# A change to a kernel

A Trainium2 kernel in raw Bass. Each change is traced through the code before it is run; then its result is given, and at the end why.

## The inputs

From the reference program:

~~~python
D_MODEL = 1024
BATCH = 1
SEQ = 128
DEPTH = 1
DEC_BATCH = 1
DEC_SEQ = 512
PAST_LEN = 256
GRID_W = 64
HEAD_DIM = 64
GROUP_W = D_MODEL // 4
D_MIX = 4 * GROUP_W
H_A = GROUP_W // HEAD_DIM
DK_A = HEAD_DIM
DV_A = HEAD_DIM
W_A = H_A * HEAD_DIM
H_B = GROUP_W // HEAD_DIM
DK_B = HEAD_DIM
DV_B = HEAD_DIM
W_B = H_B * HEAD_DIM
H_C = GROUP_W // HEAD_DIM
DK_C = HEAD_DIM
DV_C = HEAD_DIM
W_C = H_C * HEAD_DIM
W_D = GROUP_W
GDN_CONV = 5
HYENA_CONV = 3
HYENA_ORDER = 2
CHUNK = 64
HGRN_CHUNK = 16
POS_BANDS = 16
POS_DIM = 1 + 2 * POS_BANDS
FILTER_HIDDEN = 64
HYENA_TARGET = 1e-2
HYENA_FAST_DECAY = 0.3
HYENA_SLOW_DECAY = 1.5
N_EXPERTS = 64
TOP_K = 8
D_EXPERT = 128
D_SHARED = 128
ROUTED_SCALE = 2.5
EPS = 1e-6
IN_SIZES = (W_A, W_A, W_A, W_A, 2 * H_A, 2 * H_A,
            W_B, W_B, W_B, 2 * W_B,
            W_C, W_C, W_C, W_C, 2 * H_C, 2 * H_C,
            3 * W_D)
N_IN = 4 * W_A + 4 * H_A + 5 * W_B + 4 * W_C + 4 * H_C + 3 * W_D
~~~

The reference program's inputs, by name, type and shape:

~~~text
x_prompt: float32 [1, 128, 1024]
x_sample: float32 [1, 512, 1024]
c: float32 [1, 1024]
state_gdn: float32 [1, 1, 2, 4, 64, 64]
state_hgrn: float32 [1, 1, 2, 4, 64, 64]
state_mlstm_c: float32 [1, 1, 2, 4, 64, 64]
state_mlstm_n: float32 [1, 1, 2, 4, 64]
state_mlstm_m: float32 [1, 1, 2, 4]
c_ctx: float32 [1024]
norm1_g: float32 [1, 1024]
norm2_g: float32 [1, 1024]
w_mod: float32 [1, 1024, 6144]
b_mod: float32 [1, 6144]
w_in: float32 [1, 1024, 4128]
gdn_conv: float32 [1, 5, 768]
gdn_a_log: float32 [1, 2, 4]
gdn_dt_bias: float32 [1, 2, 4]
gdn_norm_g: float32 [1, 64]
hgrn_lb_logits: float32 [1, 2, 256]
hgrn_norm_g: float32 [1, 64]
mlstm_f_bias: float32 [1, 2, 4]
mlstm_norm_g: float32 [1, 64]
hyena_conv: float32 [1, 3, 768]
filt_w1: float32 [1, 33, 64]
filt_b1: float32 [1, 64]
filt_w2: float32 [1, 64, 64]
filt_b2: float32 [1, 64]
filt_w3: float32 [1, 64, 1024]
filt_freq: float32 [1, 64]
hyena_d: float32 [1, 2, 256]
w_out: float32 [1, 1024, 1024]
router_w: float32 [1, 1024, 64]
router_bias: float32 [1, 64]
exp_w_gate: float32 [1, 64, 1024, 128]
exp_w_up: float32 [1, 64, 1024, 128]
exp_w_down: float32 [1, 64, 128, 1024]
sh_w_gate: float32 [1, 1024, 128]
sh_w_up: float32 [1, 1024, 128]
sh_w_down: float32 [1, 128, 1024]
final_g: float32 [1024]
~~~

## The kernel

This version passes the check below. Parts that the changes do not touch are left out, as marked.

~~~python
import concourse.bass as bass
from concourse import mybir
from contextlib import ExitStack
import numpy as np
P = 128
D = 1024
KT = D // P
NT = 5
TOK = NT * P
SMP = 512
GW = 64
NE = 64
# ... lines 13 to 16 left out
SPILL = TOK * TOPK // P
WIDE, MIDDLE = 8, 48
WHOLE = MIDDLE - 2
SHARED = WIDE + (NE - MIDDLE - WIDE) // 2
STATIC = WHOLE + SHARED
COLS = STATIC + 2 + SPILL + NE - MIDDLE + 2
# ... lines 23 to 46 left out
    after = np.stack([row > col, row < col], 1)
# ... lines 48 to 97 left out
def rank_places():
    rows = np.zeros((P, 5))
    for r in range(NE):
        first = P if r < MIDDLE else P // 2
        both = first + P // 2 if r < WIDE else first
        if r < WHOLE:
            place = P * r
        elif r < MIDDLE:
            place = P * (STATIC + r - WHOLE)
        elif r >= NE - WIDE:
            place = P * (WHOLE + r - (NE - WIDE)) + P // 2
        else:
            place = P * (WHOLE + WIDE) + P // 2 * (r - MIDDLE)
        jump = P * (WHOLE + r) - first - place if r < WIDE else 0
        rows[r] = place + 1, first, both, jump, P * (STATIC + 2) - both - place - jump
# ... lines 113 to 117 left out
def trunk_program(nc, T):
# ... lines 119 to 128 left out
    with ctx:
# ... lines 130 to 139 left out
            def done(self, ins):
                self.n += 1
                ins.then_inc(self.sem, 1)
                self.eng.wait_ge(self.sem, self.n)
        PS = ctx.enter_context(nc.psum_tensor("PS", [P, 8, 512], F))
        cst = sb("cst", sum(CONST_W.values()))
# ... lines 146 to 153 left out
        after = at["after"].rearrange("p (d n) -> p d n", d=2)
        IDENT_W = CONST_W["ident"] + CONST_W["ones"]
        ARENA = 53200 - sum(CONST_W.values())
        arena = sb("arena", ARENA)
# ... lines 158 to 230 left out
        def outputs_before(g):
            return sum(1 for a, _ in OUTPUTS if a < g)
# ... lines 233 to 424 left out
        with nc.Block() as block:
            @block.sync
            def _(sp):
# ... lines 428 to 482 left out
                for n in range(3, len(GROUPS)):
                    free = outputs_before(n - 2)
                    while q < CHUNKS_BY.get(n, CHUNKS):
                        assert q < KT * (1 + sum(a < outputs_before(n) for a in SUM_AFTER))
# ... lines 487 to 564 left out
            def _(pe):
# ... lines 566 to 697 left out
                for n, (g, i) in enumerate(OUTPUTS):
# ... lines 699 to 754 left out
                    else:
                        src = hTp if name in ("ib", "fb") and i < 4 else hT
                        if src is hTp:
# ... lines 758 to 2013 left out
        (f_dft, f_h, f_hs, f_lag, f_sq, f_sum, f_nrm, f_ne, f_nr, f_rn, f_H, f_odd, f_Ht, f_row, f_h1, c_Z, c_odd, c_sd, c_pr, c_Y,
         c_pq, c_y, c_out, c_z1, c_tr, c_trt) = (sem("f_" + n) for n in
         "dft h hs lag sq sum nrm ne nr rn H odd Ht row h1 cZ codd csd cpr cY cpq cy cout cz1 ctr ctrt".split())
# ... lines 2017 to 2039 left out
        U = 4
# ... lines 2041 to 2057 left out
        iota, pair_less, slot_no = index[:, 0:P], index[:, P:P + PAIRS], index[:, P + PAIRS:P + PAIRS + 1]
        quarter_no = index[:, P + PAIRS + 1:P + PAIRS + 2]
        places = index[:, P + PAIRS + 2:P + PAIRS + 7]
        slot_of = index[:, P + PAIRS + 7:P + PAIRS + 7 + P]
        token_row, pair_row = kept(COLS).bitcast(U32), kept(COLS).bitcast(U32)
        quarter_row = kept(4 * COLS).bitcast(U32).rearrange("p (c g) -> p c g", g=4)
        block_expert = kept(P + 1)[0:1].bitcast(U32)
        token_col = [kept(1).bitcast(U32) for _ in range(2)]
        pair_col = [kept(1).bitcast(U32) for _ in range(2)]
        gate_of = kept(PAIRS).rearrange("p (t k) -> p t k", t=NT)
        D1 = kept(NT * NE).rearrange("p (t n) -> p t n", t=NT)
        d8 = kept(PAIRS).rearrange("p (t k) -> p t k", t=NT)
        taken = [r1_at + NT * NE]
        def scratch(words):
            taken[0] += words
            assert taken[0] <= r1_at + 8192
            return part(taken[0] - words, words)
        off = scratch((NT + 1) * NE).rearrange("p (t n) -> p t n", t=NT + 1)
        cum = [scratch(2 * NE) for _ in range(2)]
        biased = scratch(NT * NE).rearrange("p (t n) -> p t n", t=NT)
        top8, gsum = scratch(PAIRS).rearrange("p (t k) -> p t k", t=NT), scratch(NT)
        cmpb, ecol, ngf = scratch(NE), scratch(1), scratch(1)
        dest, hi, lo = scratch(PAIRS), scratch(PAIRS), scratch(PAIRS)
        at_slot = [scratch(TOPK * P).rearrange("p (k n) -> p k n", k=TOPK) for _ in range(2)]
        at_block = [scratch(TOPK * COLS).rearrange("p (k n) -> p k n", k=TOPK) for _ in range(2)]
        slots, halved, pair_at = scratch(COLS), scratch(COLS), scratch(COLS)
        sides = scratch(P)
        late = [scratch(NT * NE).rearrange("p (t n) -> p t n", t=NT) for _ in range(2)]
        far, falling, key, key_own, key_col, above, at_rank, expert_at, rank_col = (
            scratch(n) for n in (NE, NE, NE, NE, 1, NE, NE, NE, 1))
        placed, place_rows = (scratch(5 * NE).rearrange("p (i n) -> p i n", i=5) for _ in range(2))
        FIRST1, FIRST, BOTH, JUMP, SPILL1 = (place_rows[:, i, :] for i in range(5))
        spread_ident = [scratch(P).rearrange("p (a s) -> p a s", a=4) for _ in range(4)]
        xg = [part(r1_at + D * i, D).rearrange("p (g c) -> p g c", g=4) for i in range(U)]
        xT = [part(r1_at + U * D + D * i, D).rearrange("p (k n) -> p k n", k=KT) for i in range(2)]
        yb = [part(y_at + 1024 * i, 1024) for i in range(U)]
        gact = [part(r2_at + 4096 + P * i, P) for i in range(2)]
        hid = [part(r2_at + 4352 + P * i, P) for i in range(2)]
        mid = [part(r1_at + 6656 + P * i, P) for i in range(2)]
        chosen = part(r1_at + 6144, TOPK * NE).rearrange("p (k n) -> p k n", k=TOPK)
        weigh = [part(r2_at + 4608 + P * i, P) for i in range(12)] + [part(y_at + 4096 + P * i, P) for i in range(8)]
        GB = 14
        back = [part(r1_at + 1024 * i, 1024) for i in range(GB)]
        CHOICES = (0, 4, 1, 5, 2, 6, 3, 7)
        fjunk = part(r2_at + 12288, 1024)
        m_idx, m_cnt, m_off, m_hi, m_at, m_bl, m_tab, m_ecol, m_erow, m_exp, m_tok = (
            sem("m_" + n) for n in "idx cnt off hi at bl tab ecol erow exp tok".split())
        f_own, g_pe, g_dve, g_sum, g_step = (sem("z_" + n) for n in "own pe dve sum step".split())
        g_in = [sem(f"g_in{i}") for i in range(GB)]
        s_w, s_gu, s_up, s_act, s_hid, s_ps, s_acc = (sem("s_" + n) for n in "w gu up act hid ps acc".split())
        h2_out, x_col, y_col, m_slots, m_rows = sem("h2_out"), sem("x_col"), sem("y_col"), sem("m_slots"), sem("m_rows")
        m_quart, m_key, m_rank, m_put, m_rcol, m_place, m_rrow, m_order = (
            sem("m_" + n) for n in "quart key rank put rcol place rrow order".split())
        e_mid, e_mT = sem("e_mid"), sem("e_mT")
        e_w, e_x = [sem(f"e_w{j}") for j in range(W)], [sem(f"e_x{j}") for j in range(U)]
        e_turn, e_tr, e_xT, e_gu, e_silu, e_hid, e_ps, e_y = (sem("e_" + n) for n in "turn tr xT gu silu hid ps y".split())
        g_of, g_diag, g_first = (sem("g_" + n) for n in "of diag first".split())
        e_out = [sem(f"e_out{j}") for j in range(U)]
        f_x2, f_sq2, f_mn, f_rt, f_y, y_out = (sem("f2_" + n) for n in "x2 sq mn rt y out".split())
# ... lines 2117 to 2124 stand in the diff
            loads.append(r)
            blocks.append((r, (len(loads) - 1,)))
        for r in range(WIDE):
            whole(r)
            loads.append(NE - WIDE + r)
            blocks.append((WHOLE + r, (len(loads) - 2, len(loads) - 1)))
        for r in range(WIDE, WHOLE):
            whole(r)
            if r % 8 == 6 and r < 8 * (SHARED - WIDE) + WIDE:
                n = r // 8 - 1
                loads += [MIDDLE + 2 * n, MIDDLE + 2 * n + 1]
                blocks.append((WHOLE + WIDE + n, (len(loads) - 2, len(loads) - 1)))
        assert len(blocks) == STATIC and len(loads) == NE - 2 and sorted(c for c, _ in blocks) == list(range(STATIC))
        last_use = {n: b for b, (_, used) in enumerate(blocks) for n in used}
        halves = [sum(len(blocks[c][1]) > 1 for c in range(b + 1)) for b in range(STATIC)]
# ... lines 2140 to 2151 stand in the diff
            @block.sync
            def _(sp):
                sp.dma_start(part(r2_at + 8228, 512), T["dfts"][:, 4096:4608]).then_inc(f_dft, 16)
                sp.dma_start(inv5.rearrange("p q g n -> p (q g n)"), T["dfts"][:, 2048:4096]).then_inc(f_dft, 16)
                wo = T["w_out"].rearrange("a (k p) n -> p (a k) n", p=P)
                sp.wait_ge(f_H, 3)
                for k in range(3):
                    sp.dma_start(w_out[k], wo[:, k, :]).then_inc(o_w, 16)
                sp.wait_ge(c_Z, 3)
                for k in range(3, 5):
                    sp.dma_start(w_out[k], wo[:, k, :]).then_inc(o_w, 16)
                sp.wait_ge(c_pr, 2)
                for k in range(5, 8):
                    sp.dma_start(w_out[k], wo[:, k, :]).then_inc(o_w, 16)
                sp.wait_ge(c_pq, 4)
                sp.dma_start(xt[:, 0:4, :], T["x_sample"].rearrange("a (t p) d -> p (a t) d", p=P)).then_inc(o_x, 16)
                sp.dma_start(xt[:, 4, :], T["x_prompt"].rearrange("a p d -> p (a d)")).then_inc(o_x, 16)
                sp.wait_ge(c_z1, 8)
                sp.wait_ge(c_Z, 6)
                sp.dma_start(rw[:, :, :], T["router_w"].rearrange("a (p k) n -> p (a k) n", k=KT)).then_inc(o_rw, 16)
                sp.dma_start(rb, T["router_bias"].to_broadcast([P, NE])).then_inc(o_rb, 16)
                wg = T["exp_w_gate"].rearrange("a e (p k) f -> p (a e) k f", k=KT)
                wu = T["exp_w_up"].rearrange("a e (p k) f -> p (a e) k f", k=KT)
                y_pairs = T["y_rows"].rearrange("(t p k) d -> p t k d", p=P, k=TOPK)
                wd = T["exp_w_down"].rearrange("a e f d -> f (a e) d")
                sp.dma_start(eg[SHW], T["sh_w_gate"].rearrange("a (p k) f -> p (a k) f", k=KT)).then_inc(s_w, 16)
                sp.dma_start(eu[SHW], T["sh_w_up"].rearrange("a (p k) f -> p (a k) f", k=KT)).then_inc(s_w, 16)
                sp.dma_start(ed[SHW], T["sh_w_down"].rearrange("a f d -> f (a d)")).then_inc(s_w, 16)
                sp.dma_start(index, T["index"]).then_inc(m_idx, 16)
                h2_tokens = T["h2_rows"].rearrange("(t a) c -> t (a c)", a=4)
                def load_block(e, j):
                    sp.dma_start(eg[j], wg[:, bass.ds(e, 1)].rearrange("p a k f -> p (a k) f")).then_inc(e_w[j], 16)
                    sp.dma_start(eu[j], wu[:, bass.ds(e, 1)].rearrange("p a k f -> p (a k) f")).then_inc(e_w[j], 16)
                    sp.dma_start(ed[j], wd[:, bass.ds(e, 1)].rearrange("p a d -> p (a d)")).then_inc(e_w[j], 16)
                def expert_of(n):
                    return sp.value_load(block_expert[0:1, loads[n]:loads[n] + 1], min_val=0, max_val=NE - 1)
                sp.wait_ge(m_order, 1)
                ranked = [expert_of(n) for n in range(W)]
                load_block(ranked[0], 0)
                load_block(ranked[1], 1)
                for t in range(NT):
                    sp.wait_ge(b_cp, 2 * t + 2)
                    sp.dma_start(h2_tokens[t * P:(t + 1) * P], h2[:, t, :]).then_inc(h2_out, 16)
                sp.wait_ge(s_ps, 2 * NT)
                load_block(ranked[2], 2)
                sp.wait_ge(h2_out, 16 * NT)
                load_block(ranked[3], 3)
                load_block(ranked[4], 4)
                sp.wait_ge(f_own, NT)
                load_block(ranked[5], 5)
                e = expert_of(W)
                for n in range(W, NE - 2):
                    now = e
                    if n + 1 < NE - 2:
                        e = expert_of(n + 1)
                    sp.wait_ge(e_ps, last_use[n - W] + 1)
                    load_block(now, n % W)
                groups = group_count(sp)
                with sp.Fori(0, groups) as i:
                    for j in range(2):
                        e = sp.value_load(block_expert[0:1, bass.ds(2 * i + (NE + j), 1)], min_val=0, max_val=NE - 1)
                        sp.wait_ge(e_out[LIST + j], 16 * i + 16 * (STATIC // U))
# ... lines 2214 to 2216 left out
                stored = 16 * groups + 16 * (STATIC // U)
                sp.compute_val(stored)
                for j in range(U):
# ... lines 2220 to 2237 left out
            def _(pe):
# ... lines 2239 to 2445 left out
                def table(t):
# ... lines 2447 to 2450 left out
                    for k in range(TOPK):
                        mm = pe.matmul(PS[:, 6, 0:COLS], at_slot[t % 2][:, k, :], at_block[t % 2][:, k, :],
# ... lines 2453 to 2494 left out
                pe.wait_ge(m_slots, 3)
                for g in range(4):
                    mm = pe.matmul(PS[:, 7, COLS * g:COLS * g + COLS], spread_ident[g].rearrange("p a s -> p (a s)"), slots, start=True, stop=True)
                mm = pe.matmul(PS[:, 7, 4 * COLS:4 * COLS + SHARED], sides, pair_at[:, WHOLE:STATIC], start=True, stop=True)
                mm.then_inc(m_rows, 1)
                def transpose_x(b, j, fetched):
                    pe.wait_ge(e_x[j], fetched)
# ... lines 2502 to 2504 left out
                def x_ready(b):
                    if by_vector(b) is not None:
                        pe.wait_ge(e_turn, by_vector(b))
# ... lines 2508 to 2537 left out
                transpose_x(0, 0, fetched(0))
                for b, (_, used) in enumerate(blocks):
# ... lines 2540 to 2546 left out
                    if b + 1 < STATIC and by_vector(b + 1) is None:
                        transpose_x(b + 1, (b + 1) % U, fetched(b + 1))
# ... lines 2549 to 2552 left out
                down(STATIC - 1, (STATIC - 1) % 2, [n % W for n in blocks[-1][1]])
                groups = group_count(pe)
                with pe.Fori(0, groups) as i:
                    for j in range(2):
                        transpose_x(None, LIST + j, 16 * i + (ROUNDS_X[j] + 16))
                        if j:
                            down(2 * i + STATIC, 0, [LIST_W])
# ... lines 2560 to 2562 left out
                    down(2 * i + (STATIC + 1), 1, [LIST_W + 1])
                for t in range(NT):
                    for k in range(4, TOPK):
# ... lines 2566 to 2571 left out
                        if t < 2 and k == 4:
                            pe.wait_ge(e_y, 2 * groups + STATIC)
# ... lines 2574 to 2578 left out
            def _(dve):
# ... lines 2580 to 2758 left out
                i.then_inc(m_slots, 1)
# ... lines 2760 to 2776 left out
                dve_order.done(dve.tensor_tensor(expert_at, at_rank, iota[:, 0:NE], ALU.mult))
                dve.tensor_reduce(rank_col, expert_at, AX.X, ALU.add).then_inc(m_rcol, 1)
                dve.wait_ge(m_place, 1)
                dve_order.done(dve.tensor_copy(place_rows.rearrange("p i n -> p (i n)"), PS[:, 7, 0:5 * NE]))
                a, b = cum
                c = a[:, NE:]
                dve_order.done(dve.tensor_tensor(c, off[:, NT, :], BOTH, ALU.subtract))
                dve.wait_ge(m_rrow, 1)
                dve.tensor_copy(block_expert[0:1, 0:NE], PS[0:1, 6, 5 * NE:6 * NE])
                dve.tensor_copy(block_expert[0:1, NE:NE + 2], PS[0:1, 6, 5 * NE + WHOLE:5 * NE + MIDDLE]).then_inc(m_order, 1)
                dve_order.done(dve.tensor_scalar(c, c, 1.0 / P, (P - 1) / (2 * P), ALU.mult, ALU.add))
                dve_order.done(dve.tensor_scalar(c, c, MAGIC, None, ALU.add))
                dve.tensor_scalar(c, c, -MAGIC, 0.0, ALU.add, ALU.max).then_inc(m_off, 1)
                dve.wait_ge(m_off, NT + 1)
                s = 1
                while s < NE:
                    dve_order.done(dve.tensor_tensor(b[:, NE:], a[:, NE:], a[:, NE - s:2 * NE - s], ALU.add))
                    a, b = b, a
                    s *= 2
                incl, excl = a[:, NE:], a[:, NE - 1:2 * NE - 1]
                dve_order.done(dve.tensor_scalar(cmpb, incl, slot_no, None, ALU.is_le))
                dve.tensor_reduce(ecol, cmpb, AX.X, ALU.add).then_inc(m_ecol, 1)
                dve_order.done(dve.scalar_tensor_tensor(out=far, in0=excl, scalar=float(P), in1=SPILL1, op0=ALU.mult, op1=ALU.add))
                dve.tensor_tensor(late[0], D1, spread(FIRST, 1, NT), ALU.is_ge)
                dve_order.done(dve.tensor_tensor(late[1], D1, spread(BOTH, 1, NT), ALU.is_ge))
                dve.tensor_tensor(late[0], late[0], spread(JUMP, 1, NT), ALU.mult)
                dve.tensor_tensor(late[1], late[1], spread(far, 1, NT), ALU.mult)
                dve_order.done(dve.tensor_tensor(D1, D1, spread(FIRST1, 1, NT), ALU.add))
                dve_order.done(dve.tensor_tensor(D1, D1, late[0], ALU.add))
                dve_order.done(dve.tensor_tensor(D1, D1, late[1], ALU.add))
                dve_order.done(dve.tensor_tensor(D1, D1, mask, ALU.mult))
                for t in range(NT):
                    i = dve.max(d8[:, t, :], D1[:, t, :])
                dve_order.done(i)
                d8_all = d8.rearrange("p t k -> p (t k)")
                dve_order.done(dve.tensor_scalar(hi, d8_all, 1.0 / P, -(P + 1) / (2 * P), ALU.mult, ALU.add))
                dve_order.done(dve.tensor_scalar(dest, d8_all, -1.0, None, ALU.add))
                dve_order.done(dve.tensor_scalar(hi, hi, MAGIC, None, ALU.add))
                dve.tensor_scalar(hi, hi, -MAGIC, None, ALU.add).then_inc(m_hi, 1)
                dve.wait_ge(m_hi, 1)
                dve_order.done(dve.tensor_scalar(lo, hi, -float(P), None, ALU.mult))
                dve_order.done(dve.tensor_tensor(lo, lo, dest, ALU.add))
                for t in range(NT):
                    if t >= 2:
                        dve.wait_ge(m_tab, t - 1)
                    for n in range(t * TOPK, (t + 1) * TOPK):
                        i = dve.tensor_scalar(at_block[t % 2][:, n % TOPK, :], iota[:, 0:COLS], hi[:, n:n + 1], pair_less[:, n:n + 1],
                                              ALU.is_equal, ALU.mult)
                    i.then_inc(m_bl, 1)
                    dve.tensor_tensor(at_slot[t % 2][:, :, :], spread(slot_of, 1, TOPK),
                                      spread(lo[:, t * TOPK:(t + 1) * TOPK], 2, P), ALU.is_equal).then_inc(m_at, 1)
                dve_order.done(dve.tensor_scalar(ngf, incl[:, NE - 1:NE], 0.5, 0.25, ALU.mult, ALU.add))
                dve_order.done(dve.tensor_scalar(ngf, ngf, MAGIC, None, ALU.add))
                dve_order.done(dve.tensor_scalar(ngf, ngf, -MAGIC, None, ALU.add))
                dve_order.done(dve.tensor_copy(block_expert[0:1, P:P + 1], ngf[0:1, :]))
                dve.wait_ge(m_erow, 1)
                dve.tensor_scalar(block_expert[0:1, NE + 2:P], PS[0:1, 7, 6 * NE:6 * NE + NE - 2], float(NE - 1), None, ALU.min).then_inc(m_exp, 1)
                dve.wait_ge(m_tab, NT)
                dve_order.done(dve.tensor_scalar(halved, PS[:, 6, 0:COLS], TOPK * TOK - (TOPK - 1) / 2, 1.0 / TOPK, ALU.add, ALU.mult))
                dve_order.done(dve.tensor_scalar(halved, halved, MAGIC, None, ALU.add))
# ... lines 2837 to 2847 stand in the diff
                    dve.wait_ge(e_x[j], fetched(b))
                    if b >= 2:
                        dve.wait_ge(e_gu, b - 1)
                    dve.transpose(xT[j % 2].rearrange("p k (g s) -> p g k s", s=32),
                                  xg[j].rearrange("p g (i k) -> p g k i", i=32)).then_inc(e_turn, 1)
                def hidden(b, j, first=False):
                    dve.wait_ge(e_silu, b + 1)
                    if not first:
                        dve.wait_ge(e_ps, b - 1)
                    dve.tensor_tensor(hid[j % 2], gact[j % 2], PS[:, j % 2, P:2 * P], ALU.mult).then_inc(e_hid, 1)
                def gates_of(t):
                    if t:
                        dve.wait_ge(g_of, t)
                    dve_order.done(dve.tensor_tensor(chosen, spread(D1[:, t, :], 1, TOPK), spread(d8[:, t, :], 2, NE), ALU.is_equal))
                    dve_order.done(dve.tensor_tensor(chosen, chosen, spread(gate[:, t, :], 1, TOPK), ALU.mult))
                    dve.tensor_reduce(gate_of[:, t, :], chosen, AX.X, ALU.add).then_inc(g_of, 1)
                def own(t):
                    dve.wait_ge(s_acc, 2 * t + 2)
                    dve_order.done(dve.tensor_tensor(acc[:, t, :], acc[:, t, :], gate_row[:, 1, t // 4, :], ALU.mult))
                    dve.tensor_tensor(xt[:, t, :], xt[:, t, :], acc[:, t, :], ALU.add).then_inc(f_own, 1)
                def middle(b):
                    dve.wait_ge(e_silu, b + 1)
                    if halves[b] > 2:
                        dve.wait_ge(e_mT, halves[b] - 2)
                    dve.tensor_tensor(mid[b % 2], gact[b % 2], PS[:, b % 2, P:2 * P], ALU.mult).then_inc(e_mid, 1)
                def turned_middle(b):
                    dve.wait_ge(e_mT, halves[b])
# ... lines 2875 to 2881 stand in the diff
                    else:
                        hidden(b, b % U, b < 2)
                    if b + 2 < STATIC and by_vector(b + 2) is not None:
                        turn_x(b + 2)
                    if len(used) > 1:
                        turned_middle(b)
                    if b < NT:
                        own(b)
                    elif b < 2 * NT:
                        gates_of(b - NT)
                groups = group_count(dve)
                with dve.Fori(0, groups) as i:
                    hidden(2 * i + STATIC, 0)
                    hidden(2 * i + (STATIC + 1), 1)
                dve.wait_ge(f_own, NT)
                dve.wait_ge(o_fg, 16)
                def last_mean(t):
                    dve.wait_ge(f_sq2, t + 1)
                    dve.tensor_scalar(sumsq[:, t:t + 1], sumsq[:, t:t + 1], 1.0 / D, EPS, ALU.mult, ALU.add).then_inc(f_mn, 1)
                def last_scale(t):
                    dve.wait_ge(f_rt, t + 1)
                    dve_order.done(dve.reciprocal(rstd[:, t:t + 1], rstd[:, t:t + 1]))
                    dve.scalar_tensor_tensor(out=acc[:, t, :], in0=xt[:, t, :], scalar=rstd[:, t:t + 1], in1=fin_row,
                                             op0=ALU.mult, op1=ALU.mult).then_inc(f_y, 1)
                def choice(t, k):
                    n = TOPK * t + CHOICES.index(k)
                    dve.wait_ge(g_in[n % GB], 16 * (n // GB + 1))
                    return back[n % GB]
                for t in range(NT):
                    for k in range(1, 4):
                        row = choice(t, k)
                        if k == 1:
                            dve.wait_ge(g_first, t + 1)
                        else:
                            dve.wait_ge(g_dve, 3 * t + k - 1)
                        dve.scalar_tensor_tensor(out=acc[:, t, :], in0=row, scalar=gate_of[:, t, k:k + 1], in1=acc[:, t, :],
                                                 op0=ALU.mult, op1=ALU.add).then_inc(g_dve, 1)
                        if k == 1 and t > 0:
                            last_mean(t - 1)
                    if t > 0:
                        last_scale(t - 1)
                    dve.wait_ge(g_pe, 4 * t + 4)
                    dve.wait_ge(g_dve, 3 * t + 3)
                    dve.tensor_tensor(acc[:, t, :].rearrange("p (h n) -> p h n", h=2), acc[:, t, :].rearrange("p (h n) -> p h n", h=2),
                                      PS[:, 4 + 2 * (t % 2):6 + 2 * (t % 2), :], ALU.add).then_inc(g_sum, 1)
                    dve.wait_ge(g_sum, t + 1)
                    dve.tensor_tensor(acc[:, t, :], acc[:, t, :], gate_row[:, 1, t // 4, :], ALU.mult).then_inc(g_step, 1)
                    dve.wait_ge(g_step, t + 1)
                    dve.tensor_tensor(xt[:, t, :], xt[:, t, :], acc[:, t, :], ALU.add).then_inc(f_x2, 1)
                    dve.wait_ge(f_x2, t + 1)
                last_mean(NT - 1)
                last_scale(NT - 1)
            @block.scalar
            def _(act):
                act_order = Steps(act, "act_order2")
                def gate_row_out(n):
                    act.wait_ge(o_gr, n + 1)
                    dst = gate_row[:, n // 2, n % 2, :].rearrange("p (q k) -> p k q", k=KT)
                    for half in range(2):
# ... lines 2941 to 2989 left out
                signal_odd_out(1, 1)
                def squares(t):
                    act.wait_ge(o_x1, 2 * t + 2)
                    act.activation(part(r1_at + 4096, D), xt[:, t, :], ACT.Square, accum_out=sumsq[:, t:t + 1]).then_inc(n2_sq, 1)
                    act.wait_ge(n2_sq, t + 1)
                def roots(i, ts):
                    act.wait_ge(n2_mean, i + 1)
                    act.activation(rstd[:, ts], sumsq[:, ts], ACT.Sqrt).then_inc(n2_root, 1)
                def scaled(k):
                    act.wait_ge(n2_tr, k + 1)
                    act.activation(h2T[:, k, 0:SMP], PS[:, 1 + k % 3, :], ACT.Identity, scale=scl2[:, k, 0:1],
                                   bias=modT[:, 3, k, 0:1]).then_inc(n2_p, 1)
                for t in range(4):
                    squares(t)
                roots(0, slice(0, 4))
                act.wait_ge(o_scl, 1)
                for k in range(1, KT, 2):
                    scaled(k)
                squares(4)
                roots(1, slice(4, 5))
                act.wait_ge(n2_tr, KT + 1)
                for k in range(KT):
                    act.activation(h2T[:, k, SMP:TOK], PS[:, 4 + k // 4, k % 4 * P:(k % 4 + 1) * P], ACT.Identity, scale=scl2[:, k, 1:2],
                                   bias=modT[:, 3, k, 1:2]).then_inc(n2_p, 1)
                for t in range(NT):
                    act.wait_ge(r_ps, t + 1)
                    act.activation(score[:, t, :], PS[:, LOGIT_BANK[t], 0:NE], ACT.Sigmoid).then_inc(r_sig, 1)
                def row_copy(n):
                    t, half = n // 2, n % 2
                    act.wait_ge(b_ps, n + 1)
                    dst = h2[:, t, :].rearrange("p (q k) -> p k q", k=KT)[:, 4 * half:4 * half + 4, :]
                    act.activation(dst, PS[:, 4 + n % 2, :].rearrange("p (k q) -> p k q", k=4), ACT.Copy).then_inc(b_cp, 1)
                act.wait_ge(s_gu, 1)
                act.activation(sact.rearrange("p (b n) -> p b n", b=2), PS[:, 0:2, 0:320], ACT.Silu).then_inc(s_act, 1)
                def shared_out(n):
                    t, half = n // 2, n % 2
                    act.wait_ge(s_ps, n + 1)
                    act.activation(acc[:, t, 512 * half:512 * half + 512], PS[:, n % 4, :], ACT.Copy).then_inc(s_acc, 1)
                for n in range(4):
                    row_copy(n)
                act.wait_ge(s_gu, 2)
                act.activation(sup.rearrange("p (b n) -> p b n", b=2), PS[:, 2:4, 0:320], ACT.Copy).then_inc(s_up, 1)
                for n in range(4, 2 * NT):
                    row_copy(n)
                for n in range(2 * NT):
                    shared_out(n)
                def silu(b, j, first=False):
                    act.wait_ge(e_gu, b + 1)
                    if not first:
                        act.wait_ge(e_hid, b - 1)
                    act.activation(gact[j % 2], PS[:, j % 2, 0:P], ACT.Silu).then_inc(e_silu, 1)
                def take_y(b, j, free=None):
                    act.wait_ge(e_ps, b + 1)
                    if free is not None:
                        act.wait_ge(e_out[j], free)
                    act.activation(yb[j].rearrange("p (h n) -> p h n", h=2), PS[:, 4 + 2 * (j % 2):6 + 2 * (j % 2), :],
                                   ACT.Copy).then_inc(e_y, 1)
                act.wait_ge(s_hid, 1)
                def copy_xT(j, transposed):
# ... lines 3049 to 3054 stand in the diff
                        copy_xT((b + 1) % U, by_tensor(b + 1))
                    if b:
                        take_y(b - 1, (b - 1) % U, 16 * ((b - 1) // U) if b > U else None)
                take_y(STATIC - 1, (STATIC - 1) % U, 16 * ((STATIC - 1) // U))
                groups = group_count(act)
                with act.Fori(0, groups) as i:
                    for j in range(2):
                        copy_xT(j, 2 * i + (COPIES + j + 1))
                        if j:
                            take_y(2 * i + STATIC, LIST, 16 * i + 16 * (STATIC // U))
                        silu(2 * i + (STATIC + j), j)
                    take_y(2 * i + (STATIC + 1), LIST + 1, 16 * i + 16 * (STATIC // U))
                def weigh_out(t):
                    for k in range(4, TOPK):
                        i = act.activation(weigh[4 * t + k - 4], ident, ACT.Copy, scale=gate_of[:, t, k:k + 1])
                    i.then_inc(g_diag, 1)
                def first_choice(t):
                    n = TOPK * t
                    act.wait_ge(g_in[n % GB], 16 * (n // GB + 1))
                    if t < 3:
                        act.wait_ge(e_ps, STATIC)
                    act.activation(acc[:, t, :], back[n % GB], ACT.Copy, scale=gate_of[:, t, 0:1]).then_inc(g_first, 1)
                act.wait_ge(g_of, NT)
                for t in range(NT):
                    weigh_out(t)
                first_choice(0)
                for t in range(NT):
                    if t + 1 < NT:
                        first_choice(t + 1)
                    act.wait_ge(f_x2, t + 1)
                    act.activation(fjunk, xt[:, t, :], ACT.Square, accum_out=sumsq[:, t:t + 1]).then_inc(f_sq2, 1)
                    act.wait_ge(f_sq2, t + 1)
                    act.wait_ge(f_mn, t + 1)
                    act.activation(rstd[:, t:t + 1], sumsq[:, t:t + 1], ACT.Sqrt).then_inc(f_rt, 1)
            @block.gpsimd
            def _(pool):
                pool_order = Steps(pool, "pool_order2")
                def first_lag(t):
                    pool.wait_ge(f_hs, TAP_ORDER.index(t) + 1)
                    pool_order.done(pool.tensor_tensor(lag_tmp, hsd[0:1, t, 0], hsd[0:1, t, 1], ALU.add))
                    for side in range(2):
                        i = pool.tensor_scalar(hsd[0:1, t, side], lag_tmp, 0.5, None, ALU.mult)
                    i.then_inc(f_lag, 1)
                first_lag(0)
                for t in range(1, 4):
                    pool.wait_ge(f_sq, t + 1)
                    if t >= 2:
                        pool.wait_ge(f_sum, t - 1)
                    pool.tensor_tensor(hsum, hsum, hsq, ALU.add).then_inc(f_sum, 1)
                def gate_diag(n):
                    if n == 1:
                        pool.wait_ge(f_hs, NT)
                    elif n >= 2:
                        pool.wait_ge(o_gr, n - 1)
                    pool.tensor_tensor(gdiag[n % 2], spread(ident, 1, KT), spread(modT[:, 2 + 3 * (n // 2), :, n % 2], 2, P),
                                       ALU.mult).then_inc(o_gd, 1)
                def add_sides(sums, n):
                    pool.wait_ge(f_sum, n)
                    pool.tensor_tensor(sums[:, 0], sums[:, 0], sums[:, 1], ALU.add).then_inc(f_sum, 1)
                first_lag(4)
                add_sides(hsum, 3)
                gate_diag(0)
                gate_diag(1)
                pool.wait_ge(f_sq, NT)
                add_sides(hsq, 4)
                pool.wait_ge(c_pq, 2)
                gate_diag(2)
                gate_diag(3)
                pool.wait_ge(o_x, 32)
                for n in range(2 * NT):
                    t, half = n // 2, n % 2
                    w = slice(512 * half, 512 * half + 512)
                    pool.wait_ge(o_mul, n + 1)
                    pool.tensor_tensor(xt[:, t, w], xt[:, t, w], otmp[half], ALU.add).then_inc(o_x1, 1)
                pool.wait_ge(s_act, 1)
                pool.wait_ge(s_up, 1)
                pool.tensor_tensor(shid, sact, sup, ALU.mult).then_inc(s_hid, 1)
                pool.wait_ge(h2_out, 16 * NT)
                h2_tokens = T["h2_rows"].rearrange("(t a) c -> t (a c)", a=4)
                def gather_quarters(j, rows):
                    for g in range(4):
                        pool.indirect_dma_start(xg[j][:, g, :], None, T["h2_rows"], bass.IndirectOffsetOnAxis(rows[:, g:g + 1], 0),
                                                bounds_check=4 * TOK - 1, oob_is_err=False).then_inc(e_x[j], 16)
                def gather_rows(j, rows):
                    pool.indirect_dma_start(xg[j].rearrange("p g c -> p (g c)"), None, h2_tokens, bass.IndirectOffsetOnAxis(rows, 0),
                                            bounds_check=TOK - 1, oob_is_err=False).then_inc(e_x[j], 16)
                def scatter(j, rows):
                    pool.indirect_dma_start(T["y_rows"], bass.IndirectOffsetOnAxis(rows, 0), yb[j], None,
                                            bounds_check=TOPK * TOK - 1, oob_is_err=False).then_inc(e_out[j], 16)
# ... lines 3144 to 3150 stand in the diff
                    if b == VECTOR.index(True):
                        pool.wait_ge(m_quart, 1)
# ... lines 3153 to 3159 stand in the diff
                def store(b, again=None):
                    if b == 0:
                        pool.wait_ge(m_tok, 2)
                    pool.wait_ge(e_y, b + 1)
                    if again is not None:
                        pool.wait_ge(e_out[b % U], again)
                    scatter(b % U, pair_row[:, blocks[b][0]:blocks[b][0] + 1])
                LAG = 5
                for b in range(STATIC):
                    fetch(b)
                    if b >= LAG:
                        store(b - LAG)
                for b in range(STATIC - LAG, STATIC - 2):
                    store(b)
                groups = group_count(pool)
                pool.wait_ge(e_turn, TURNS)
                with pool.Fori(0, groups) as i:
                    for j in range(2):
                        block, copied, free = 2 * i + (STATIC + j), 2 * i + (j + 1), 2 * i + COPIES
                        pool.compute_val(block)
                        pool.compute_val(copied)
                        pool.compute_val(free)
                        pool.wait_ge(e_tr, free)
                        pool.tensor_copy(token_col[j], token_row[:, bass.ds(block, 1)]).then_inc(x_col, 1)
                        pool.wait_ge(h2_out, 16 * NT)
                        pool.wait_ge(x_col, copied)
                        gather_rows(LIST + j, token_col[j])
                    again = 16 * i + 16 * (STATIC // U)
                    pool.compute_val(again)
                    for b in range(STATIC - 2, STATIC):
                        store(b, again)
                    for j in range(2):
                        block, copied, kept_free = 2 * i + (STATIC + j), 2 * i + (j + 1), 16 * i + 16 * (STATIC // U)
                        evicted = block + 1
                        pool.compute_val(block)
                        pool.compute_val(copied)
                        pool.compute_val(kept_free)
                        pool.compute_val(evicted)
                        pool.wait_ge(e_out[LIST + j], kept_free)
                        pool.tensor_copy(pair_col[j], pair_row[:, bass.ds(block, 1)]).then_inc(y_col, 1)
                        pool.wait_ge(h2_out, 16 * NT)
                        pool.wait_ge(y_col, copied)
                        pool.wait_ge(h2_out, 16 * NT)
                        pool.wait_ge(e_y, evicted)
                        scatter(LIST + j, pair_col[j])
_IN = ['x_prompt', 'x_sample', 'c', 'state_gdn', 'state_hgrn', 'state_mlstm_c', 'state_mlstm_n',
       'state_mlstm_m', 'c_ctx', 'norm1_g', 'norm2_g', 'w_mod', 'b_mod', 'w_in', 'gdn_conv', 'gdn_a_log',
       'gdn_dt_bias', 'gdn_norm_g', 'hgrn_lb_logits', 'hgrn_norm_g', 'mlstm_f_bias', 'mlstm_norm_g',
       'hyena_conv', 'filt_w1', 'filt_b1', 'filt_w2', 'filt_b2', 'filt_w3', 'filt_freq', 'hyena_d',
       'w_out', 'router_w', 'router_bias', 'exp_w_gate', 'exp_w_up', 'exp_w_down', 'sh_w_gate',
       'sh_w_up', 'sh_w_down', 'final_g']
_OUT = [("y_prompt", (1, P, D)), ("y_sample", (1, SMP, D)), ("new_gdn", (1, 1, 2, 4, HD, HD)),
        ("new_hgrn", (1, 1, 2, 4, HD, HD)), ("new_c", (1, 1, 2, 4, HD, HD)), ("new_n", (1, 1, 2, 4, HD)),
        ("new_m", (1, 1, 2, 4))]
def kernel(**inputs):
    import concourse.bacc as bacc
    from concourse.bass_utils import run_bass_kernel_spmd
    nc = bacc.Bacc("TRN2", target_bir_lowering=False, num_devices=1)
    arrays, T = {}, {}
# ... lines 3219 to 3235 left out
    return tuple(r.results[0]["out_" + name] for name, _ in _OUT)
~~~

## The check

Each version is built for the chip and then run in the instruction-level simulator with its race detector on. The run must end, and the outputs must be finite and agree with the reference within bounds. A version can fail by a data race, a semaphore race, a deadlock, NaN or inf, wrong values, a read of memory that it has not written, or a refusal by the build. The simulator fills memory that was never written with NaN and refuses most reads of bytes that still belong to an earlier tile. The race detector takes semaphore waits and drains, with what follows from them, as order. Queue order serves between TensorE's matmuls and transposes, except in the row-tile case below; on another engine it does not order a compute instruction's write after an earlier compute instruction's read, whatever the distance. It also counts as data races, when nothing orders them, two engines on one PSUM bank and 32-partition quadrant, reads included; two matmuls from different row tiles of one tiling mode into one bank and quadrant; and two Pool instructions in which different Q7 cores both read or both write the same 16 partitions, the cores being counted from each operand's start partition. A wait on an engine's compute instruction covers its earlier compute instructions. Most reads of SBUF or PSUM bytes last written under another tensor's name are refused, padding included.

## Change 1, to the kernel above

~~~diff
--- before.py
+++ after.py
@@ -2117,8 +2117,8 @@
         def group_count(eng):
             eng.wait_ge(m_exp, 1)
             return eng.value_load(block_expert[0:1, P:P + 1], min_val=0, max_val=MOST) + 1
-        VECTOR = tuple(j % 2 == 1 for j in range(U))
-        turns = [sum(VECTOR[c % U] for c in range(b + 1)) for b in range(STATIC)]
+        VECTOR = [b >= 6 and b % 2 == 1 for b in range(STATIC)]
+        turns = [sum(VECTOR[0:b + 1]) for b in range(STATIC)]
         TURNS, COPIES = turns[-1], STATIC - turns[-1]
         loads, blocks = [], []
         def whole(r):
@@ -2140,12 +2140,12 @@
         LIST, LIST_W = STATIC % U, len(loads) % W
         assert 60 % W == 0 and LIST == LIST_W == 2 and max(last_use[NE - 2 - W + j] - j for j in range(2)) <= STATIC - U
         def by_vector(b):
-            return turns[b] if VECTOR[b % U] else None
+            return turns[b] if VECTOR[b] else None
         def by_tensor(b):
-            return None if VECTOR[b % U] else b + 1 - turns[b]
+            return None if VECTOR[b] else b + 1 - turns[b]
         def fetched(b):
-            return (64 if VECTOR[b % U] else 16) * (b // U + 1)
-        ROUNDS_X = [(64 if VECTOR[LIST + j] else 16) * (STATIC // U) for j in range(2)]
+            return sum(64 if VECTOR[c] else 16 for c in range(b % U, b + 1, U))
+        ROUNDS_X = [fetched(STATIC - U + j) for j in range(2)]
         def x_piece(j, k):
             return xg[j].rearrange("p g c -> p (g c)")[:, k:D:KT]
         with nc.Block() as block:
@@ -2837,11 +2837,12 @@
                 dve.tensor_scalar(token_row, halved, -MAGIC, None, ALU.add).then_inc(m_tok, 1)
                 dve.tensor_scalar(slots, halved, -MAGIC, 4.0, ALU.add, ALU.mult).then_inc(m_slots, 1)
                 dve.tensor_scalar(pair_at, PS[:, 6, 0:COLS], float(TOPK * TOK), None, ALU.add).then_inc(m_slots, 1)
+                dve.wait_ge(m_slots, 3)
+                dve.tensor_copy(pair_row[:, 0:WHOLE], pair_at[:, 0:WHOLE])
+                dve_order.done(dve.tensor_copy(pair_row[:, STATIC:COLS], pair_at[:, STATIC:COLS]))
                 dve.wait_ge(m_rows, 1)
                 dve.tensor_scalar(quarter_row, PS[:, 7, 0:4 * COLS].rearrange("p (g c) -> p c g", g=4), quarter_no, None,
                                   ALU.add).then_inc(m_quart, 1)
-                dve.tensor_copy(pair_row[:, 0:WHOLE], pair_at[:, 0:WHOLE])
-                dve_order.done(dve.tensor_copy(pair_row[:, STATIC:COLS], pair_at[:, STATIC:COLS]))
                 dve.tensor_copy(pair_row[:, WHOLE:STATIC], PS[:, 7, 4 * COLS:4 * COLS + SHARED]).then_inc(m_tok, 1)
                 def turn_x(b):
                     j = b % U
@@ -2875,7 +2876,8 @@
                     if b >= 2:
                         dve.wait_ge(e_ps, b - 1)
                     dve.tensor_copy(hid[b % 2], PS[:, b % 2, 2 * P:3 * P]).then_inc(e_hid, 1)
-                turn_x(1)
+                if by_vector(1) is not None:
+                    turn_x(1)
                 for b, (_, used) in enumerate(blocks):
                     if len(used) > 1:
                         middle(b)
@@ -3049,6 +3051,7 @@
                     act.wait_ge(e_tr, transposed)
                     act.activation(xT[j % 2].rearrange("p (h k) n -> p h (k n)", h=2), PS[:, 2:4, :], ACT.Copy).then_inc(e_xT, 1)
                 copy_xT(0, 1)
+                act.wait_ge(m_quart, 1)
                 for b in range(STATIC):
                     silu(b, b % U, b < 2)
                     if b + 1 < STATIC and by_tensor(b + 1) is not None:
@@ -3144,7 +3147,7 @@
                 def fetch(b):
                     j = b % U
                     if b >= U:
-                        if VECTOR[j]:
+                        if VECTOR[b - U]:
                             pool.wait_ge(e_turn, by_vector(b - U))
                         else:
                             pool.wait_ge(e_tr, by_tensor(b - U))
@@ -3153,7 +3156,7 @@
                     elif b == VECTOR.index(False):
                         pool.wait_ge(m_tok, 1)
                     col = blocks[b][0]
-                    if VECTOR[j]:
+                    if VECTOR[b]:
                         gather_quarters(j, quarter_row[:, col, :])
                     else:
                         gather_rows(j, token_row[:, col:col + 1])
~~~

### Trace

1. Hunks in order.
 - 2117: `VECTOR` becomes a list per block, true for odd b >= 6; `turns`, `TURNS` and `COPIES` follow.
 - 2140: `by_vector`, `by_tensor`, `fetched` and `ROUNDS_X` index by block. Touched: thresholds of `e_turn`, `e_tr`, `e_xT`, `e_x`.
 - 2837: two `pair_row` copies move ahead of `wait_ge(m_rows, 1)`, behind a new `wait_ge(m_slots, 3)`.
 - 2875: `turn_x(1)` becomes conditional.
 - 3049: ACT gains `wait_ge(m_quart, 1)` after `copy_xT(0, 1)`.
 - 3144 and 3153: `fetch` tests `VECTOR[b - U]` and `VECTOR[b]`. Touched: `xg`, `quarter_row`, `token_row`.

2. Constants. WHOLE = 46, SHARED = 8 + 8//2 = 12, STATIC = 58. True entries are 7, 9, ..., 57, which is 26. So TURNS = 26 and COPIES = 32 (before, 29 each). by_tensor: 0→1, 1→2, 6→7, 8→9-1=8, 56→57-25=32. by_vector: 7→1, 9→2, 57→26. Each counter is dense, with no gap.

3. Do `e_x` thresholds match the increments? Slot 3: block 3 brings 16 and block 7 four times 16, so `fetched(7)` = 80. Slot 1: blocks 1 and 5 give 32, so `fetched(9)` = 96. Slot 2 stays at 16 per round. `ROUNDS_X` takes `fetched(54)` = 14·16 = 224 and `fetched(55)` = 16 + 13·64 = 848. STATIC - U = 54 is slot 2 = LIST, and 55 is slot 3. The list gathers add 16 per trip, and PE waits `16 * i + (ROUNDS_X[j] + 16)`: 240 and 864 on the first trip. Every wait asks for the full total. The counts agree.

4. Is `xg` reused too early? `fetch(4)` waits e_tr >= 1, `fetch(5)` 2, `fetch(7)` by_tensor(3) = 4, `fetch(9)` by_tensor(5) = 6. `fetch(11)` waits e_turn >= 1, since `VECTOR[7]` is true. The branch tests the block that last used the slot, which is right in the mixed rounds 7 and 9. The list waits `e_turn, TURNS` = 26, beyond block 55's turn, and e_tr >= 2i + 32, beyond block 54's transpose. Later trips cover both list transposes.

5. Blocks 1, 2 and 3 are now fetched after `m_tok` 1 only; `m_quart` is first asked for at `VECTOR.index(True)` = 7. Does a gather overwrite live scratch? Words from r1_at: off 320-704, cum to 960, biased to 1280, top8 to hi/lo ending 1511, at_slot 1511-3559, at_block 3559-5447, slots 5447-5565, halved to 5683, pair_at to 5801, sides to 5929, late to 6569. xg[1] to xg[3] fill 1024-4096. PE reads at_slot and at_block in `table`; DVE passes `dve.wait_ge(m_tab, NT)` before `token_row` raises m_tok. The DVE uses of cum, hi and lo precede it too, and ecol's reader is covered by DVE's `wait_ge(m_erow, 1)`. After m_tok 1 only halved, slots, pair_at, sides and spread_ident (7659 up) are live, all above 4096. No overlap remains.

6. xT[1] is 5120-6144, over at_block[1]'s tail, slots, halved, pair_at, sides and late[0]. Formerly DVE wrote it for block 1, behind its own reads. Now ACT does, through `copy_xT(1, 2)`. Could PE still be reading slots and sides, or DVE pair_at? ACT's `wait_ge(m_quart, 1)` precedes the loop. m_quart rises on the `quarter_row` op, issued after `dve.wait_ge(m_rows, 1)` (PE's reads of slots, sides, pair_at) and after both moved copies, whose end `dve_order.done` waits on. The one op left, `pair_row[:, WHOLE:STATIC]`, reads PSUM only. That is the reason for the move, and it holds. `copy_xT(0, 1)` ahead of the wait writes 4096-5120, at_block only, finished at m_tab.

7. The moved copies read pair_at, the third m_slots increment: one at the line `i.then_inc(m_slots, 1)`, one on slots, one on pair_at. The wait for 3 is reachable and orders the read after the write on the same engine. `store(0)` still waits `m_tok, 2`, after all pair_row writes.

8. Alternation on xT[1]. ACT writes it for blocks 1, 3, 5, DVE from 7. `turn_x(7)` waits e_gu >= 6, so gu(5) has read it. For ACT's block 3, e_tr >= 4 stands for transpose 3, which PE queues after gu(1) because `transpose_x(b + 1, ...)` sits in iteration b; a wait on a PE matmul or transpose covers its earlier ones. The list's first `copy_xT(1, 34)` comes after gu(57) likewise.

9. PSUM banks 2:4 now take transposes of adjacent blocks 0 to 6. Can transpose b+1 hit banks that ACT is still copying for b? PE must have waited e_xT for b before gu(b), and gu(b) should precede the transpose. The e_xT branch of `x_ready`, and its call site, are in lines left out. The list already runs adjacent tensor blocks through the same banks. Nothing printed contradicts the order.

10. Bank 7: DVE reads it for quarter_row and pair_row, and down(1) writes banks 6 and 7. The old e_turn wait for block 1 covered this; does anything now? down(1) needs hid[1], which DVE writes in iteration 1 (`turned_middle(1)`, raising e_hid), after the pair_row copy. Ordered. gu(3) overwrites bank 1 after down(1), queued behind that same e_hid.

11. Values: are shared blocks valid on the tensor path, since blocks 1, 3, 5 are shared? Blocks 32 and 50 (r = 22 and 38) are shared at even b and already used that path. `quarter_row` gives partition (a, s) quarter a of token g·32+s; the 32×32 transpose yields row p, column p·8+k. `x_piece` takes k:D:KT, the same element. Results match.

12. Deadlock? ACT's m_quart wait needs PE's m_rows matmuls, queued before `transpose_x(0, 0, ...)`, and DVE, which needs nothing from ACT's loop. `turn_x(7)` stands in DVE iteration 5 before `turned_middle(5)`; it needs fetch(7), which follows store(1) in Pool iteration 6. store(1) needs take_y(1), hence down(1) and DVE iteration 1. No cycle. Without `turn_x(1)`, DVE begins at hidden(0), satisfied by silu(0).

13. Weighing: no fault appears in the printed lines. The riskiest new access is ACT's write of xT[1] over slots, pair_at and sides, closed by `act.wait_ge(m_quart, 1)`. What risk remains lies in the unseen PE lines, namely the e_xT order on banks 2:4 and any other use of `VECTOR[b % U]`. The forecast is that the version should pass.

Verdict before the run: it passes the check (chance of passing: 86 in 100).

### Result

The version passed the check. It also gave the right result on a Trainium2 chip.

## Why change 1 passed

A near version failed with a data race:

~~~text
RaceCondition: Single-core race (core 0)
WRITE(arena) without proper synchronization with prior op READ(arena) which is DVE instruction #1039, but this WRITE is only synchronized with DVE instructions through #1037.
Prior Instruction I-10289 : DVE TensorCopy out=[dt.uint32@arena_set+43429:[[48464, 128], [1, 46]]] in=[dt.float32@arena_set+15923:[[48464, 128], [1, 46]]] 
Current Instruction I-10941 : ACT Activation wait:S[e_tr]>=2 out=[dt.float32@arena_set+15360:[[48464, 128], [1, 1024]]] in=[dt.float32@PS_set+1024:[[4096, 128], [1, 1024]], 0, 1, 0] func=ActivationFunctionType.Copy  update:S[e_xT]++1
~~~

From that version to this one:

~~~diff
--- before.py
+++ after.py
@@ -2838,9 +2838,10 @@
                 dve.tensor_scalar(slots, halved, -MAGIC, 4.0, ALU.add, ALU.mult).then_inc(m_slots, 1)
                 dve.tensor_scalar(pair_at, PS[:, 6, 0:COLS], float(TOPK * TOK), None, ALU.add).then_inc(m_slots, 1)
+                dve.wait_ge(m_slots, 3)
+                dve.tensor_copy(pair_row[:, 0:WHOLE], pair_at[:, 0:WHOLE])
+                dve_order.done(dve.tensor_copy(pair_row[:, STATIC:COLS], pair_at[:, STATIC:COLS]))
                 dve.wait_ge(m_rows, 1)
                 dve.tensor_scalar(quarter_row, PS[:, 7, 0:4 * COLS].rearrange("p (g c) -> p c g", g=4), quarter_no, None,
                                   ALU.add).then_inc(m_quart, 1)
-                dve.tensor_copy(pair_row[:, 0:WHOLE], pair_at[:, 0:WHOLE])
-                dve_order.done(dve.tensor_copy(pair_row[:, STATIC:COLS], pair_at[:, STATIC:COLS]))
                 dve.tensor_copy(pair_row[:, WHOLE:STATIC], PS[:, 7, 4 * COLS:4 * COLS + SHARED]).then_inc(m_tok, 1)
                 def turn_x(b):
@@ -3051,4 +3052,5 @@
                     act.activation(xT[j % 2].rearrange("p (h k) n -> p h (k n)", h=2), PS[:, 2:4, :], ACT.Copy).then_inc(e_xT, 1)
                 copy_xT(0, 1)
+                act.wait_ge(m_quart, 1)
                 for b in range(STATIC):
                     silu(b, b % U, b < 2)
~~~

The weakest place is `xT[1]`. It starts at `U * D + D` = 5120 words past `r1_at` and runs to 6144, across `pair_at` at 5683 to 5801. While block 1 was transposed by DVE, its write stood behind DVE's own reads. Now `copy_xT((b + 1) % U, by_tensor(b + 1))` on ACT writes it, waiting only `e_tr` >= 2.

The added `act.wait_ge(m_quart, 1)` keeps this right. `m_quart` rises on the `quarter_row` op, which now stands behind `dve.wait_ge(m_rows, 1)` and behind both `pair_at` copies, the second finished by `dve_order.done`.

The near version lacked that wait, and its copies stood after `quarter_row`. Its message names a DVE TensorCopy of 46 words from arena word 15923 and an ACT Activation writing 1024 words from 15360. The difference, 563, equals 5683 - 5120, so the pair is `pair_row[:, 0:WHOLE]` against the copy into `xT[1]`. The order reaching DVE #1037 is likely the `pair_at` op, known through PE's `pe.wait_ge(m_slots, 3)`. Adding the ACT wait alone, without moving the copies, would leave them after the `m_quart` increment; not run.

The rule comes from the message and the stated check: a write needs synchronization with an earlier read on another engine. The Trainium skill's overview likewise calls unsynchronized access a real hazard.

The trace in hindsight. The forecast was right. Step 6 decided it: it found the new ACT writer of `xT[1]` over `pair_at` and closed it by the `m_quart` wait together with the moved copies, exactly what the near version lacked. Its address recounts: COLS = 118 puts `pair_at` at 5683. Step 9 rested on left-out lines for the `e_xT` order on banks 2:4; step 5's closing of `ecol` relied on an unseen reader. The pass settles both for the simulator's run, and the right result on the chip agrees. Step 13's doubt about another use of `VECTOR[b % U]` is settled for this run too.

To carry over. When a buffer's writer moves from one engine to another, list the scratch that the buffer overlaps and check that the new engine's wait covers the old engine's last read there. Check that the increment waited on rides on the last of those reads, on a later compute instruction or explicit drain of that engine, or on an instruction behind a wait for one of these or behind such a drain.
